# A change to a kernel

A Trainium2 kernel in Tile for eight cores. Each change is traced through the code before it is run; then its result is given, and at the end why.

## The inputs

From the reference program:

~~~python
D_MODEL = 1024
BATCH = 1
SEQ = 512
DEPTH = 1
HEAD_DIM = 64
ROT_DIM = HEAD_DIM // 4
ROPE_THETA = 500000.0
BLOCK = 128
A_Q_HEADS = 16
A_KV_HEADS = 4
A_WINDOW = 128
B_GROUPS = ((128, 1), (512, 4), (2048, 16))
B_NG = len(B_GROUPS)
B_HEADS_PER_GROUP = 4
B_HEADS = B_NG * B_HEADS_PER_GROUP
A_Q_W = A_Q_HEADS * HEAD_DIM
A_KV_W = A_KV_HEADS * HEAD_DIM
B_W = B_HEADS * HEAD_DIM
SPLITS = (A_Q_W, A_Q_W + A_KV_W, A_Q_W + 2 * A_KV_W, A_Q_W + 2 * A_KV_W + B_W, A_Q_W + 2 * A_KV_W + 2 * B_W)
IN_W = A_Q_W + 2 * A_KV_W + 3 * B_W
A_OUT_W = A_Q_W
B_OUT_W = B_HEADS_PER_GROUP * HEAD_DIM
N_BRANCH = 2
D_FF = ((8 * D_MODEL // 3 + 255) // 256) * 256
DN_ALPHA = (2 * DEPTH) ** 0.25
DN_BETA = (8 * DEPTH) ** -0.25
LN_EPS = 1e-5
NEG = -1e30
kernel_name = "hybrid_gated_window_dilated_encoder_layer"
_drawn_inputs = setup_float32
def setup_float32(seed: int = 0) -> dict:
    key = jax.random.key(0)
    ks = jax.random.split(key, 16)
    f32 = jnp.float32
    n = lambda k, shape, sc: jax.random.normal(k, shape, f32) * sc
    x = jax.random.normal(ks[0], (BATCH, SEQ, D_MODEL), f32)
    w_in = n(ks[1], (DEPTH, D_MODEL, IN_W), D_MODEL ** -0.5)
    col_scale = np.ones((IN_W,), np.float32)
    col_scale[SPLITS[1]:SPLITS[2]] = DN_BETA
    col_scale[SPLITS[4]:] = DN_BETA
    w_in = w_in * jnp.asarray(col_scale)
    a_sink = n(ks[2], (DEPTH, A_Q_HEADS), 0.5)
    w_gate = n(ks[3], (DEPTH, D_MODEL, N_BRANCH * D_MODEL), D_MODEL ** -0.5)
    b_gate = n(ks[4], (DEPTH, N_BRANCH * D_MODEL), 0.1)
    w_br_a = n(ks[5], (DEPTH, A_OUT_W, D_MODEL), A_OUT_W ** -0.5)
    w_br_b = n(ks[6], (DEPTH, B_OUT_W, D_MODEL), B_OUT_W ** -0.5)
    w_out = n(ks[7], (DEPTH, D_MODEL, D_MODEL), DN_BETA * D_MODEL ** -0.5)
    ln1_g = 1.0 + n(ks[8], (DEPTH, D_MODEL), 0.02)
    ln1_b = n(ks[9], (DEPTH, D_MODEL), 0.02)
    w_ff_gate = n(ks[10], (DEPTH, D_MODEL, D_FF), D_MODEL ** -0.5)
    w_ff_up = n(ks[11], (DEPTH, D_MODEL, D_FF), D_MODEL ** -0.5)
    w_ff_down = n(ks[12], (DEPTH, D_FF, D_MODEL), DN_BETA * D_FF ** -0.5)
    ln2_g = 1.0 + n(ks[13], (DEPTH, D_MODEL), 0.02)
    ln2_b = n(ks[14], (DEPTH, D_MODEL), 0.02)
    return {"x": x, "w_in": w_in, "a_sink": a_sink, "w_gate": w_gate, "b_gate": b_gate,
            "w_br_a": w_br_a, "w_br_b": w_br_b, "w_out": w_out, "ln1_g": ln1_g, "ln1_b": ln1_b,
            "w_ff_gate": w_ff_gate, "w_ff_up": w_ff_up, "w_ff_down": w_ff_down,
            "ln2_g": ln2_g, "ln2_b": ln2_b}
def setup_float32(seed=0):
    import zlib
    import numpy as np
    out = dict(_drawn_inputs(seed))
    spreads = {}
    factors = {'a_sink': 28.054,
     'w_gate': 5.626,
     'b_gate': 33.163,
     'w_br_a': 2.975,
     'w_br_b': 3.147,
     'ln1_g': 2.879,
     'ln1_b': 2.736,
     'ln2_g': 7.546,
     'ln2_b': 7.888}
    for name, (base, spread) in spreads.items():
        noise = np.random.default_rng([zlib.crc32(name.encode()), seed]).standard_normal(out[name].shape)
        drawn = base * np.exp(spread * noise) if base else spread * noise
        out[name] = __import__('jax').numpy.asarray(drawn.astype(out[name].dtype))
    for name, factor in factors.items():
        out[name] = (out[name] * factor).astype(out[name].dtype)
    return out
def setup_inputs():
    return {k: jnp.asarray(v).astype(jnp.bfloat16) for k, v in setup_float32(0).items()}
~~~

## The kernel

This version passes the check below.

~~~python
import numpy as np
import ml_dtypes
import concourse.bass as bass
from concourse import mybir
BF = mybir.dt.bfloat16
F32 = mybir.dt.float32
AF = mybir.ActivationFunctionType
OP = mybir.AluOpType
AX = mybir.AxisListType
ALL = ("core_a", "core_b", "hbm")
GROUPS = [list(range(8))]
S, D = 512, 1024
ALPHA = 2.0 ** 0.25
EPS = 1e-5
NEG = -1e30
HC = ((0, 128), (256, 96), (128, 128))
ET = mybir.EngineType
ORDER = (
    "PQ RQ RaQ P1 TQ R1 Ra1 P0 EQ T1 P3 R0 Ea1 Ra0 T0 P2 Ea0 Ra3 R3 SA01 R2 Ra2 SA00 T3 Qa0 Ea3 MA01 MA00 XA01 "
    "Q0 XA00 NA01 DA01 NA00 DA00 ZA01 T2 R4 Ra4 Qa1 VA01 Q1 Ea2 ZA00 T4 R5 Ra5 SA11 VA00 SA10 E4 Ea4 O0 MA11 "
    "T5 SA21 W0 Ea5 g00 XA11 E5 MA21 NA11 MA10 XA21 g01 DA11 XA10 NA21 DA21 n00 NA10 SB0 DA10 k00 n01 k01 ZA11 "
    "MB0 ZA21 Gg0 VA11 SA20 VA21 ZA10 MA20 g10 XB0 VA10 NB0 SB1 XA20 DB0 n10 Z0B0 NA20 MB1 Z1B0 DA20 k10 V0B0 "
    "O1 V1B0 ZA20 W1 SA31 VA20 OB0 XB1 g11 MA31 WB0 NB1 XA31 G0 DB1 O2 NA31 n11 Z0B1 DA31 k11 Z1B1 W2 SA30 "
    "V0B1 oB0 YA0 Gg1 MA30 V1B1 XA30 TS NA30 YB0 t10 DA30 ZA31 OB1 t20 ZA30 VA31 WB1 VA30 MX0 O3 m00 m10 W3 "
    "Ko1 WO0 G1 oB1 YA1 r_0 q_0 PM0 YB1 c10 t11 sq0 u_0 t21 ho0 Ko4 MX1 hf0 HT0 m11 e00 e10 m01 Gb0 Ga0 Ko2 "
    "WO1 FE00 r_1 q_1 PM1 FO00 c11 sq1 u_1 FO01 sl00 ho1 hf1 hm00 HT1 FO02 sl01 e01 e11 hm01 Ga1 Gb1 sl02 hm02 "
)
ON_ACT = {"DA00", "DA10", "DA20", "DA31", "W1", "W2", "W3", "WB0"}
EA_DVE = {"Ea0", "Ea2"}
EV_DVE = {("A01", 0), ("A20", 0)}
def input_shard_spec():
    return {
        "w_gate": (None, None, ALL),
        "b_gate": (None, ALL),
        "w_ff_gate": (None, None, ALL),
        "w_ff_up": (None, None, ALL),
        "w_ff_down": (None, ALL, None),
    }
def _tables():
    bf = ml_dtypes.bfloat16
    half = 8
    inv = 500000.0 ** (-np.arange(half, dtype=np.float32) / half)
    ang = np.arange(S, dtype=np.float32)[:, None] * inv[None, :].astype(np.float32)
    c, s = np.cos(ang), np.sin(ang)
    rope = np.concatenate([c, c, -s, s], 1).astype(np.float32)
    rope_nat = rope.reshape(4, 128, 32).transpose(1, 0, 2)
    t_own = lambda p: p + 2 * np.arange(2)[None, :] + 4 * np.arange(128)[:, None]
    rope_own = np.stack([rope[t_own(p)] for p in range(2)])
    q = np.arange(128)[:, None]
    k = np.arange(128)[None, :]
    left = np.where(k >= q, 0.0, NEG)
    right = np.where(k <= q, 0.0, NEG)
    ident = np.eye(128)
    cst = np.concatenate([ident, left, right], 1).astype(bf)
    mb = np.zeros((2, 128, 2, 640), np.float32)
    for par in range(2):
        own = (par + 2 * np.arange(2)[:, None] + 4 * np.arange(128)[None, :])
        for p in range(2):
            t = own[:, 64 * p:64 * p + 64].reshape(128)
            kk = 128 * p + np.arange(384)
            mb[par, :, p, 0:384] = np.where(np.abs(t[:, None] - kk[None, :]) <= 64, 0.0, NEG)
            for e in range(2):
                dt = np.abs(own[e, 64 * p:64 * p + 64][:, None] - own[e][None, :])
                mb[par, e * 64:e * 64 + 64, p, 384:512] = np.where(dt <= 256, 0.0, NEG)
                mb[par, e * 64:e * 64 + 64, p, 512:640] = np.where(dt % 16 == 0, 0.0, NEG)
    mb = mb.reshape(2, 128, 1280).astype(bf)
    m = np.arange(128)
    pair = np.where(m[:, None] % 32 == m[None, :] % 32, 1.0 / D, 0.0).astype(np.float32)
    return rope_nat.reshape(128, 128), rope_own.reshape(2, 128, 64), cst, mb, pair
def kernel(tc, ins, outs):
    nc = tc.nc
    rope_nat_c, rope_own_c, cst_c, mb_c, pair_c = _tables()
    d_rn = nc.inline_tensor(np.ascontiguousarray(rope_nat_c), name="c_rope_nat")
    d_ro = nc.inline_tensor(np.ascontiguousarray(rope_own_c), name="c_rope_own")
    d_cst = nc.inline_tensor(np.ascontiguousarray(cst_c), name="c_cst")
    d_mb = nc.inline_tensor(np.ascontiguousarray(mb_c), name="c_mb")
    d_pair = nc.inline_tensor(np.ascontiguousarray(pair_c), name="c_pair")
    x = ins["x"][0]
    w_in = ins["w_in"][0]
    out = outs[0][0]
    wiv = w_in.rearrange("(j p) c -> p j c", p=128)
    with tc.tile_pool(name="sb", bufs=1) as sb, tc.tile_pool(name="wk", bufs=4) as wk, \
            tc.manual_schedule(engines={ET.PE, ET.Activation, ET.DVE, ET.SP}):
        pid_p = nc.tensor.partition_id()
        pid_g = nc.gpsimd.partition_id()
        cst = sb.tile([128, 384], BF, name="cst")
        ident = cst[:, 0:128]
        nc.sync.dma_start(out=ident, in_=d_cst[:, 0:128])
        xs = [sb.tile([128, 1024], BF, name=f"xs{i}") for i in range(4)]
        for i in range(4):
            nc.sync.dma_start(out=xs[i][:], in_=x[i * 128:(i + 1) * 128, :])
        wa = sb.tile([128, 8, 384], BF, name="wa")
        wo = sb.tile([128, 8, 448], BF, name="wo")
        pid_s = nc.sync.partition_id()
        jj = pid_s // 2
        nc.sync.dma_start(out=wa[:, :, 0:128], in_=wiv[:, :, bass.ds(pid_s * 128, 128)])
        for n, base in enumerate((1024, 2304, 1280, 3072)):
            nc.sync.dma_start(out=wa[:, :, 128 + n * 64:192 + n * 64], in_=wiv[:, :, bass.ds(jj * 64 + base, 64)])
        for n, base in enumerate((1536, 1792, 2048, 2560, 2816, 3328, 3584)):
            nc.sync.dma_start(out=wo[:, :, n * 64:(n + 1) * 64], in_=wiv[:, :, bass.ds(jj * 64 + base, 64)])
        wg = sb.tile([128, 8, 256], BF, name="wg")
        nc.sync.dma_start(out=wg[:], in_=ins["w_gate"][0].rearrange("(j p) c -> p j c", p=128))
        bg = sb.tile([128, 256], BF, name="bg")
        nc.gpsimd.memset(bg[:], 0.0)
        nc.sync.dma_start(out=bg[0:1], in_=ins["b_gate"][:, :])
        mb = sb.tile([128, 2, 640], BF, name="mb")
        nc.sync.dma_start(out=mb[:], in_=d_mb[bass.ds(pid_s % 2, 1)].rearrange("o p (n c) -> p (o n) c", n=2))
        rn = sb.tile([128, 4, 32], F32, name="rn")
        nc.gpsimd.dma_start(out=rn[:], in_=d_rn[:, :].rearrange("p (n c) -> p n c", n=4))
        nc.gpsimd.dma_start(out=cst[:, 128:384], in_=d_cst[:, 128:384])
        ro = sb.tile([128, 2, 32], F32, name="ro")
        par_g = pid_g % 2
        nc.gpsimd.dma_start(out=ro[:], in_=d_ro[bass.ds(par_g, 1)].rearrange("o p (n c) -> p (o n) c", n=2))
        sink = sb.tile([128, 2], BF, name="sink")
        nc.gpsimd.dma_start(
            out=sink[:], in_=ins["a_sink"][0:1, bass.ds(pid_g * 2, 2)].broadcast_to([128, 2]))
        pair = sb.tile([128, 128], F32, name="pair")
        xr = sb.tile([128, 2, 256], BF, name="xr")
        lnp = {nm: sb.tile([128, 256], BF, name=nm) for nm in ("ln1_g", "ln1_b", "ln2_g", "ln2_b")}
        def load_rows():
            for p in range(2):
                nc.sync.dma_start(out=xr[:, p, :],
                                  in_=x[bass.ds(pid_s * 32 + 256 * p, 32), :].rearrange("t (c f) -> c t f", c=4))
            nc.sync.dma_start(out=pair[:], in_=d_pair[:, :])
            for nm, t in lnp.items():
                nc.sync.dma_start(out=t[:],
                                  in_=ins[nm][0:1, :].rearrange("o (c f) -> c o f", c=4).broadcast_to([4, 32, 256]))
        wbb = sb.tile([128, 4, 1024], BF, name="wbb")
        wba = [sb.tile([128, 4, 1024], BF, name=f"wba{i}") for i in range(2)]
        for i in range(2):
            nc.sync.dma_start(out=wba[i][:], in_=ins["w_br_a"][0][i * 512:(i + 1) * 512].rearrange("(j p) c -> p j c", p=128))
        nc.sync.dma_start(out=wbb[0:64], in_=ins["w_br_b"][0].rearrange("(j p) c -> p j c", p=64))
        warm = sb.tile([128, 512], BF, name="warm")
        nc.vector.memset(warm[:], 0.0)
        epst = sb.tile([128, 2], F32, name="epst")
        nc.vector.memset(epst[:, 0:1], 0.0)
        nc.vector.memset(epst[:, 1:2], EPS)
        mhalf = sb.tile([128, 1], F32, name="mhalf")
        nc.vector.memset(mhalf[:], -0.5)
        ones = sb.tile([128, 128], BF, name="ones")
        nc.vector.memset(ones[:], 0.0)
        nc.vector.memset(ones[0:1], 1.0)
        xT = sb.tile([128, 8, 512], BF, name="xT")
        stn = sb.tile([128, 4, 256], BF, name="stn")
        sto = sb.tile([128, 2, 512], BF, name="sto")
        vp = sb.tile([128, 4, 320], BF, name="vp")
        vpB = sb.tile([128, 2, 2, 128], BF, name="vpB")
        nc.vector.memset(sto[:, :, 0:384], 0.0)
        nc.vector.memset(vp[:], 0.0)
        nc.vector.memset(vpB[:], 0.0)
        nc.vector.memset(wbb[64:128], 0.0)
        qaT = sb.tile([128, 2, 512], BF, name="qaT")
        kT = sb.tile([128, 512], BF, name="kT")
        qb0T = sb.tile([128, 2, 128], BF, name="qb0T")
        qbT = sb.tile([128, 2, 2, 2, 128], BF, name="qbT")
        nc.vector.memset(qaT[64:128], 0.0)
        nc.gpsimd.memset(qbT[:], 0.0)
        kbT = sb.tile([128, 2, 128], BF, name="kbT")
        oo = [sb.tile([128, 8, 48], BF, name=f"oo{p}") for p in range(2)]
        rec = [sb.tile([128, 8, 48], BF, name=f"rec{p}") for p in range(2)]
        oBn = [sb.tile([128, 4, 32], BF, name=f"oBn{p}") for p in range(2)]
        gsb = sb.tile([128, 2, 2, 256], BF, name="gsb")
        gtmp = [sb.tile([32, 8, 256], BF, name=f"gtmp{p}") for p in range(2)]
        gq = sb.tile([128, 2, 2, 256], BF, name="gq")
        with tc.tile_pool(name="ps", bufs=2, space=bass.MemoryType.PSUM) as pp:
            NB = {"pj": 2, "S": 3, "PT": 2, "PO": 1}
            def bank(nm="pj", dt=F32, n=512):
                return pp.tile([128, 2048 // (4 if dt == F32 else 2)], dt, name=nm, bufs=NB[nm])
            def keep_warm(n, tag="PO"):
                ps = bank(tag)
                for _ in range(n):
                    nc.tensor.matmul(ps[:], lhsT=warm[:, 0:128], rhs=warm[:], start=True, stop=True)
            keep_warm(8)
            for i in range(4):
                pt = bank(("S", "PT", "S", "PT")[i], dt=BF)
                for k in range(8):
                    nc.tensor.transpose(pt[:, k * 128:(k + 1) * 128], xs[i][:, k * 128:(k + 1) * 128], ident)
                src = pt[:].rearrange("p (k t) -> p k t", k=8)
                dst = xT[:, :, i * 128:(i + 1) * 128]
                nc.vector.tensor_copy(dst[:, 0:4], src[:, 0:4])
                nc.scalar.copy(dst[:, 4:8], src[:, 4:8])
            gps, gth = {}, {}
            dum = wk.tile([128, 2], F32, name="dum")
            def op_g(p, q):
                ps = gps[p, q] = bank("PT")
                lw = xT[:, :, p * 256:(p + 1) * 256].rearrange("p k (m q) -> p k q m", q=2)
                for k in range(8):
                    nc.tensor.matmul(ps[:, 0:256], lhsT=lw[:, k, q], rhs=wg[:, k, :], start=(k == 0), stop=False)
                nc.tensor.matmul(ps[:, 0:256], lhsT=ones[:, :], rhs=bg[:, :], start=False, stop=True)
            def op_n(p, q):
                gth[p, q] = wk.tile([128, 256], F32, name="th", bufs=2)
                nc.scalar.activation(gth[p, q][:], gps[p, q][:, 0:256], AF.Tanh, scale=0.5)
            def op_k(p, q):
                nc.gpsimd.tensor_scalar(gsb[:, p, q], gth[p, q][:], 0.5, 0.5, op0=OP.mult, op1=OP.add)
            def send_g(p):
                with tc.collective(replica_groups=GROUPS, shared_outs=[gtmp[p][:]], sems=1, stream=f"g{p}") as cc:
                    inc = cc.remote_dma_broadcast_einops(gtmp[p][:], gsb[:, p], remote_sem=cc.sems[0],
                                                         rearrange="R (S a) q f -> S (a q) R f")
                    cc.wait_inc(cc.sems[0], inc, acquire=[gtmp[p][:]])
                for cq in range(4):
                    nc.sync.dma_start(out=gq[cq * 32:cq * 32 + 32, p],
                                      in_=gtmp[p][:].rearrange("t (b c) f -> t c b f", b=2)[:, cq])
            def rope(ps, nseg, tab, dests):
                seg = ps[:, 0:nseg * 64].rearrange("p (s d) -> p s d", d=64)
                ta = wk.tile([128, 5, 16], F32, name="ta")
                tb = wk.tile([128, 5, 16], F32, name="tb")
                bc = lambda a, b: tab[:, a:b].unsqueeze(1).broadcast_to([128, nseg, b - a])
                nc.vector.tensor_tensor(ta[:, 0:nseg], seg[:, :, 0:16], bc(0, 16), op=OP.mult)
                nc.vector.tensor_tensor(tb[:, 0:nseg, 0:8], seg[:, :, 8:16], bc(16, 24), op=OP.mult)
                nc.vector.tensor_tensor(tb[:, 0:nseg, 8:16], seg[:, :, 0:8], bc(24, 32), op=OP.mult)
                for sl, dv in dests:
                    nc.vector.tensor_tensor(dv[:, :, 0:16], ta[:, sl], tb[:, sl], op=OP.add)
            def rope_tail(ps, nseg, dests):
                seg = ps[:, 0:nseg * 64].rearrange("p (s d) -> p s d", d=64)
                for sl, dv in dests:
                    nc.scalar.copy(dv[:, :, 16:64], seg[:, sl, 16:64])
            wout = [sb.tile([128, 2, 1024], BF, name=f"wout{i}") for i in range(4)]
            def load_wout(i):
                nc.sync.dma_start(out=wout[i][:], in_=ins["w_out"][0][i * 256:(i + 1) * 256].rearrange("(j p) c -> p j c", p=128))
            load_wout(0)
            load_wout(1)
            load_wout(2)
            wgu = sb.tile([128, 8, 704], BF, name="wgu")
            wfd = sb.tile([128, 3, 1024], BF, name="wfd")
            def load_ff(p):
                if p == 0:
                    nc.gpsimd.tensor_copy(wout[3][0:1, 0, 0:2], oo[0][0:1, 7, 46:48])
                    load_wout(3)
                    load_rows()
                    up = ins["w_ff_up"][0].rearrange("(j p) c -> p j c", p=128)
                    nc.sync.dma_start(out=wgu[:, :, 0:352], in_=ins["w_ff_gate"][0].rearrange("(j p) c -> p j c", p=128))
                    nc.sync.dma_start(out=wgu[:, :, 384:704], in_=up[:, :, 0:320])
                    nc.sync.dma_start(out=wgu[:, :, 352:384], in_=up[:, :, 320:352])
                else:
                    nc.scalar.copy(wfd[0:1, 0, 0:2], rows[1].st[0:1, 0:2])
                    for hc, (o, m) in enumerate(HC):
                        nc.sync.dma_start(out=wfd[0:m, hc, :], in_=ins["w_ff_down"][0][o:o + m])
            pj, tr = {}, {}
            TR = "PT"
            def nat_dests(n):
                return [(slice(0, 2), stn[:, n, 128:256].rearrange("p (h d) -> p h d", d=64))]
            def own_dests(e):
                sv = sto[:, e].rearrange("p (s d) -> p s d", d=64)
                return [(slice(0, 2), sv[:, 1:3]), (slice(2, 5), sv[:, 5:8])]
            def op_PQ():
                ps = pj["q"] = bank()
                for n in range(4):
                    for k in range(8):
                        nc.tensor.matmul(ps[:, n * 128:n * 128 + 128], lhsT=xT[:, k, n * 128:(n + 1) * 128],
                                         rhs=wa[:, k, 0:128], start=(k == 0), stop=(k == 7), skip_group_check=True)
            def op_RQ():
                seg = pj["q"][:].rearrange("p (n s d) -> p n s d", n=4, d=64)
                ta = wk.tile([128, 4, 2, 16], F32, name="taq", bufs=1)
                tb = wk.tile([128, 4, 2, 16], F32, name="tbq", bufs=1)
                bc = lambda a, b: rn[:, :, a:b].unsqueeze(2).broadcast_to([128, 4, 2, b - a])
                nc.vector.tensor_tensor(ta[:], seg[:, :, :, 0:16], bc(0, 16), op=OP.mult)
                nc.vector.tensor_tensor(tb[:, :, :, 0:8], seg[:, :, :, 8:16], bc(16, 24), op=OP.mult)
                nc.vector.tensor_tensor(tb[:, :, :, 8:16], seg[:, :, :, 0:8], bc(24, 32), op=OP.mult)
                dq = stn[:, :, 0:128].rearrange("p n (s d) -> p n s d", d=64)
                nc.vector.tensor_tensor(dq[:, :, :, 0:16], ta[:], tb[:], op=OP.add)
            def op_RaQ():
                nc.scalar.copy(stn[:, :, 0:128].rearrange("p n (s d) -> p n s d", d=64)[:, :, :, 16:64],
                               pj["q"][:].rearrange("p (n s d) -> p n s d", n=4, d=64)[:, :, :, 16:64])
            def op_TQ():
                pt = tr["q"] = bank(TR, dt=BF)
                for n in range(4):
                    nc.tensor.transpose(pt[:, n * 128:(n + 1) * 128], stn[:, n, 0:128], ident)
            def op_EQ():
                for h in range(2):
                    cp(h, qaT[0:64, h], tr["q"][h * 64:h * 64 + 64, 0:512], 0.125)
            def op_P(n):
                ps = pj[n] = bank()
                for k in range(8):
                    nc.tensor.matmul(ps[:, 0:256], lhsT=xT[:, k, n * 128:(n + 1) * 128], rhs=wa[:, k, 128:384],
                                     start=(k == 0), stop=(k == 7))
            def op_R(n):
                if n < 4:
                    rope(pj[n], 2, rn[:, n], nat_dests(n))
                else:
                    rope(pj[n], 5, ro[:, n - 4], own_dests(n - 4))
            def op_Ra(n):
                if n < 4:
                    rope_tail(pj[n], 2, nat_dests(n))
                    nc.scalar.copy(vp[:, n, 64:320].rearrange("p (s d) -> p s d", d=128)[:, :, 0:64],
                                   pj[n][:, 128:256].rearrange("p (s d) -> p s d", d=64))
                else:
                    rope_tail(pj[n], 5, own_dests(n - 4))
                    nc.scalar.copy(vpB[:, n - 4, :, 0:64], pj[n][:, 320:448].rearrange("p (g d) -> p g d", d=64))
            def op_T(n):
                pt = tr[n] = bank(TR, dt=BF)
                if n < 4:
                    nc.tensor.transpose(pt[:, 0:128], stn[:, n, 128:256], ident)
                else:
                    for m in range(4):
                        nc.tensor.transpose(pt[:, m * 128:(m + 1) * 128], sto[:, n - 4, m * 128:(m + 1) * 128], ident)
            def op_E(n):
                act = f"E{n}" in ON_ACT
                e = n - 4
                for h in range(3):
                    dst = qb0T if h == 0 else qbT[:, h - 1, :, e]
                    cp(act, dst[:, :, e * 64:e * 64 + 64],
                       tr[n][:, h * 128:(h + 1) * 128].rearrange("p (q t) -> p q t", q=2), 0.125)
            def op_Ea(n):
                if n < 4:
                    cp(f"Ea{n}" not in EA_DVE, kT[:, n * 128:(n + 1) * 128], tr[n][:, 0:128])
                else:
                    nc.scalar.copy(kbT[:, n - 4], tr[n][:, 384:512])
            par = pid_p % 2
            xo = xT[:].rearrange("q k (v e p) -> q k p e v", e=2, p=2)
            def op_Qa(e):
                pj[4 + e] = bank()
                own_mm(e, 0, 192)
            def op_Q(e):
                own_mm(e, 192, 448)
            def own_mm(e, a, b):
                for k in range(8):
                    nc.tensor.matmul(pj[4 + e][:, a:b], rhs=wo[:, k, a:b], start=(k == 0), stop=(k == 7),
                                     lhsT=xo[:, k, bass.ds(par, 1), e, :].rearrange("q o v -> q (o v)"),
                                     skip_group_check=True)
            class Chain:
                t = None
                def __init__(self):
                    self.pt = {}
            def mk_a(b, h):
                c = Chain()
                lo, hi = max(b - 1, 0), min(b + 1, 3)
                c.nb, c.lo, c.b, c.h = hi - lo + 1, lo, b, h
                c.w = c.nb * 128
                c.kind, c.name = "A", f"A{b}{h}"
                def s():
                    ps = bank("S")
                    w = c.w
                    c.ps = [(ps, w + 1)]
                    nc.tensor.matmul(ps[:, 0:w], lhsT=qaT[:, h, b * 128:(b + 1) * 128],
                                     rhs=kT[:, lo * 128:(hi + 1) * 128], start=True, stop=False, skip_group_check=True)
                    if lo < b:
                        nc.tensor.matmul(ps[:, 0:128], lhsT=ident, rhs=cst[:, 128:256], start=False, stop=False,
                                         skip_group_check=True)
                    if hi > b:
                        nc.tensor.matmul(ps[:, w - 128:w], lhsT=ident, rhs=cst[:, 256:384], start=False, stop=False,
                                         skip_group_check=True)
                    nc.tensor.matmul(ps[:, w:w + 1], lhsT=ident, rhs=sink[:, h:h + 1], start=False, stop=True,
                                     skip_group_check=True)
                c.s = s
                return c
            def mk_b(p):
                c = Chain()
                c.p_, c.nb, c.kind, c.name = p, 5, "B", f"B{p}"
                def s():
                    p0, p1 = bank("S"), bank("S")
                    nc.tensor.matmul(p0[:, 0:384], lhsT=qb0T[:, p], rhs=kT[:, p * 128:p * 128 + 384], start=True,
                                     stop=False)
                    nc.tensor.matmul(p0[:, 0:384], lhsT=ident, rhs=mb[:, p, 0:384], start=False, stop=True)
                    nc.tensor.matmul(p1[:, 0:256], lhsT=ident, rhs=mb[:, p, 384:640], start=True, stop=False,
                                     skip_group_check=True)
                    for g in range(2):
                        for e in range(2):
                            nc.tensor.matmul(p1[:, g * 128:g * 128 + 128], lhsT=qbT[:, g, p, e], rhs=kbT[:, e],
                                             start=False, stop=(g == 1 and e == 1), skip_group_check=True)
                    c.ps = [(p0, 384), (p1, 256)]
                c.s = s
                return c
            def st_max(c):
                c.mx = wk.tile([128, 8], F32, name="mx", bufs=6)
                for i, (ps, w) in enumerate(c.ps):
                    nc.vector.tensor_reduce(c.mx[:, i:i + 1], ps[:, 0:w], axis=AX.X, op=OP.max, negate=True)
                if len(c.ps) == 2:
                    nc.vector.tensor_tensor(c.mx[:, 0:1], c.mx[:, 0:1], c.mx[:, 1:2], op=OP.min)
            def st_exp(c):
                c.p = wk.tile([128, 640], BF, name="pexp", bufs=4)
                o = 0
                for i, (ps, w) in enumerate(c.ps):
                    nc.scalar.activation(c.p[:, o:o + w], ps[:, 0:w], AF.Exp, bias=c.mx[:, 0:1],
                                         accum_out=c.mx[:, 2 + i:3 + i])
                    o += w
            def st_rec(c):
                if len(c.ps) == 2:
                    nc.vector.tensor_tensor(c.mx[:, 2:3], c.mx[:, 2:3], c.mx[:, 3:4], op=OP.add)
                nc.vector.reciprocal(c.mx[:, 4:5], c.mx[:, 2:3])
            def st_dg(c):
                c.dg = wk.tile([128, 128], BF, name="dg")
                cp("D" + c.name in ON_ACT, c.dg[:], ident, c.mx[:, 4:5])
            def st_pt(c, g):
                n = c.nb if c.kind == "A" else 3 - g
                pt = c.pt[g] = bank("PT")
                for m in range(n):
                    nc.tensor.matmul(pt[:, m * 128:(m + 1) * 128], lhsT=c.p[:, (3 * g + m) * 128:(3 * g + m + 1) * 128],
                                     rhs=c.dg[:], start=True, stop=True)
            def st_ev(c, g):
                if c.t is None:
                    c.t = wk.tile([128, 5, 128], BF, name="ptT", bufs=4)
                n = c.nb if c.kind == "A" else 3 - g
                sv = c.pt[g][:, 0:n * 128].rearrange("p (m q) -> p m q", q=128)
                if (c.name, g) in EV_DVE:
                    nc.vector.tensor_copy(c.t[:, 3 * g:3 * g + n], sv)
                else:
                    nc.scalar.copy(c.t[:, 3 * g:3 * g + n], sv)
            def st_pv(c, prev):
                po = c.po = bank("PO")
                if c.kind == "A":
                    for d in (prev, c):
                        for m in range(d.nb):
                            nc.tensor.matmul(po[:, 0:128], lhsT=vp[:, d.lo + m, 64 - 64 * d.h:192 - 64 * d.h],
                                             rhs=d.t[:, m], start=(d.h == 0 and m == 0),
                                             stop=(d.h == 1 and m == d.nb - 1))
                else:
                    for m in range(3):
                        nc.tensor.matmul(po[:, 0:128], lhsT=vp[:, c.p_ + m, 192:320], rhs=c.t[:, m], start=(m == 0),
                                         stop=False, skip_group_check=True)
                    for g in range(2):
                        for e in range(2):
                            nc.tensor.matmul(po[:, e * 64:e * 64 + 64], lhsT=vpB[:, e, g],
                                             rhs=c.t[:, 3 + g, e * 64:e * 64 + 64], start=False, stop=(g == 1),
                                             skip_group_check=True)
            def cp(act, out, in_, scale=None):
                if act:
                    nc.scalar.activation(out, in_, AF.Copy, scale=1.0 if scale is None else scale)
                elif scale is None:
                    nc.vector.tensor_copy(out, in_)
                else:
                    nc.vector.tensor_scalar(out, in_, scale, None, op0=OP.mult)
            def st_oe(c, act):
                if c.kind == "A":
                    p, g = c.b // 2, c.b % 2
                    cp(act, oo[p][:, g * 4:g * 4 + 4, 0:32], c.po[:, 0:128].rearrange("p (s t) -> p s t", t=32))
                else:
                    cp(act, oo[c.p_][:, :, 32:48].rearrange("d s (v e) -> d s e v", e=2),
                       c.po[:, 0:128].rearrange("d (e s v) -> d s e v", e=2, s=8))
            def send_o(p):
                with tc.collective(replica_groups=GROUPS, shared_outs=[rec[p][:]], sems=1, stream=f"o{p}") as cc:
                    inc = cc.remote_dma_broadcast_einops(rec[p][:], oo[p][:], remote_sem=cc.sems[0],
                                                         rearrange="R p S t -> S p R t")
                    cc.wait_inc(cc.sems[0], inc, acquire=[rec[p][:]])
            hmine = [[sb.tile([128, 4, 32], BF, name=f"hmine{p}{h}") for h in range(2)] for p in range(2)]
            hall = [[sb.tile([128, 8, 4, 32], BF, name=f"hall{p}{h}") for h in range(2)] for p in range(2)]
            h1f = sb.tile([128, 2, 256], F32, name="h1f")
            class Row:
                pass
            def rn_r(c, res, y):
                c.st = wk.tile([128, 8], F32, name="st")
                c.r = wk.tile([128, 256], F32, name="lnr", bufs=2)
                nc.vector.scalar_tensor_tensor(c.r[:], res, ALPHA, y, op0=OP.mult, op1=OP.add, accum_out=c.st[:, 0:1])
            def rn_sq(c):
                sq = wk.tile([128, 256], F32, name="lnsq", bufs=2)
                nc.scalar.activation(sq[:], c.r[:], AF.Square, accum_out=c.st[:, 1:2])
            def rn_pm(c, pm):
                c.pm = pm
                nc.tensor.matmul(pm[:, 0:2], lhsT=pair[:], rhs=c.st[:, 0:2], start=True, stop=True)
            def rn_c1(c):
                nc.vector.tensor_tensor(c.st[:, 2:4], c.pm[:, 0:2], epst[:], op=OP.add)
                nc.vector.scalar_tensor_tensor(c.st[:, 4:5], c.st[:, 2:3], c.st[:, 2:3], c.st[:, 3:4], op0=OP.mult,
                                               op1=OP.subtract, reverse1=True)
            def rn_rstd(c):
                nc.gpsimd.tensor_tensor(c.st[:, 6:7], c.st[:, 4:5], mhalf[:], op=OP.pow)
            def rn_u(c, g):
                c.u = wk.tile([128, 256], F32, name="lnu", bufs=2)
                nc.vector.scalar_tensor_tensor(c.u[:], c.r[:], c.st[:, 2:3], g[:], op0=OP.subtract, op1=OP.mult)
            def rn_sum(c, res, y):
                rn_r(c, res, y)
                rn_sq(c)
            def rn_stat(c, pm, g):
                rn_pm(c, pm)
                rn_c1(c)
                rn_rstd(c)
                rn_u(c, g)
            def rn_out(c, b, o):
                nc.vector.scalar_tensor_tensor(o, c.u[:], c.st[:, 6:7], b[:], op0=OP.mult, op1=OP.add)
            rows = [Row(), Row()]
            def op_oB(p, c):
                nc.vector.tensor_copy(oBn[p][:].rearrange("d j (i q) -> d j i q", q=2),
                                      rec[p][:, :, 32:48].rearrange("d (j q) i -> d j i q", q=2))
            def op_YA(p, c):
                c.ya = bank()
                for k in range(8):
                    for cq in range(4):
                        nc.tensor.matmul(c.ya[cq * 32:cq * 32 + 32, 0:256], lhsT=rec[p][:, k, 0:32],
                                         rhs=wba[k // 4][:, k % 4, cq * 256:(cq + 1) * 256],
                                         start=(k == 0), stop=(k == 7), tile_position=(0, cq * 32))
            def op_YB(p, c):
                c.yb = bank()
                for k in range(4):
                    for cq in range(4):
                        nc.tensor.matmul(c.yb[cq * 32:cq * 32 + 32, 0:256], lhsT=oBn[p][:, k, :],
                                         rhs=wbb[:, k, cq * 256:(cq + 1) * 256], start=(k == 0), stop=(k == 3),
                                         tile_position=(0, cq * 32))
            def op_t1(p, c):
                c.t1 = wk.tile([128, 256], BF, name="t1", bufs=2)
                nc.vector.tensor_tensor(c.t1[:], gq[:, p, 0], c.ya[:, 0:256], op=OP.mult)
            def op_t2(p, c):
                c.t2 = wk.tile([128, 256], BF, name="t2", bufs=2)
                nc.vector.tensor_tensor(c.t2[:], gq[:, p, 1], c.yb[:, 0:256], op=OP.mult)
            def op_MX(p, c):
                c.mx = bank("PT")
                c.mT = wk.tile([128, 2, 4, 32], BF, name="mT", bufs=2)
                for t, s0, s1 in ((c.t1, True, False), (c.t2, False, True)):
                    for h in range(2):
                        nc.tensor.matmul(c.mx[:, h * 128:(h + 1) * 128], lhsT=t[:, h * 128:(h + 1) * 128], rhs=ident,
                                         start=s0 and h == 0, stop=s1, skip_group_check=True)
            def op_m0(p, c):
                nc.vector.tensor_copy(c.mT[:, 0], c.mx[:, 0:128].rearrange("p (h t) -> p h t", h=4))
            def op_m1(p, c):
                nc.scalar.copy(c.mT[:, 1], c.mx[:, 128:256].rearrange("p (h t) -> p h t", h=4))
            def op_WO(p, c):
                c.py = bank("S")
                for k in range(8):
                    for cq in range(4):
                        nc.tensor.matmul(c.py[cq * 32:cq * 32 + 32, 0:256], lhsT=c.mT[:, k % 2, k // 2, :],
                                         rhs=wout[k // 2][:, k % 2, cq * 256:(cq + 1) * 256],
                                         start=(k == 0), stop=(k == 7), tile_position=(0, cq * 32))
            def op_r_(p, c):
                rn_r(c, xr[:, p], c.py[:, 0:256])
            def op_q_(p, c):
                rn_sq(c)
                if p == 1:
                    load_ff(1)
            def op_PM(p, c):
                rn_pm(c, bank("S"))
            def op_c1(p, c):
                rn_c1(c)
            def op_sq(p, c):
                rn_rstd(c)
            def op_u_(p, c):
                rn_u(c, lnp["ln1_g"])
            def op_ho(p, c):
                c.h1b = wk.tile([128, 256], BF, name="h1b", bufs=2)
                rn_out(c, lnp["ln1_b"], c.h1b[:])
            def op_HT(p, c):
                c.ht = bank("S", dt=BF)
                for h in range(2):
                    nc.tensor.transpose(c.ht[:, h * 128:(h + 1) * 128], c.h1b[:, h * 128:(h + 1) * 128], ident)
            def op_e0(p, c):
                nc.vector.tensor_copy(hmine[p][0][:],
                                      c.ht[:, 0:128].rearrange("p (k t) -> p k t", k=4))
            def op_e1(p, c):
                nc.scalar.copy(hmine[p][1][:],
                               c.ht[:, 128:256].rearrange("p (k t) -> p k t", k=4))
            F3 = {"oB": op_oB, "YA": op_YA, "YB": op_YB, "t1": op_t1, "t2": op_t2, "MX": op_MX, "m0": op_m0,
                  "m1": op_m1, "WO": op_WO, "r_": op_r_, "q_": op_q_, "PM": op_PM, "c1": op_c1, "sq": op_sq,
                  "u_": op_u_, "ho": op_ho, "HT": op_HT, "e0": op_e0, "e1": op_e1}
            def send_h(p, h):
                with tc.collective(replica_groups=GROUPS, shared_outs=[hall[p][h][:]], sems=1, stream=f"h{p}{h}") as cc:
                    inc = cc.remote_dma_broadcast_einops(hall[p][h][:], hmine[p][h][:], remote_sem=cc.sems[0],
                                                         repeat="R p c t -> S p R c t")
                    cc.wait_inc(cc.sems[0], inc, acquire=[hall[p][h][:]])
            hid = [sb.tile([128, 3, 256], BF, name=f"hid{p}") for p in range(2)]
            pf = [sb.tile([128, 2, 1024], BF, name=f"pf{p}") for p in range(2)]
            rs = [sb.tile([128, 8, 256], BF, name=f"rs{p}") for p in range(2)]
            ot = [sb.tile([128, 256], BF, name=f"ot{p}") for p in range(2)]
            oall = [[sb.tile([128, 8, 256], BF, name=f"oall{p}{i}") for i in range(2)] for p in range(2)]
            acc, sgt = {}, {}
            def ff1_mm(p, hc, hs):
                o, m = HC[hc]
                if hs[0] == 0:
                    acc[p, hc] = (bank("S"), bank())
                for i, ps in enumerate(acc[p, hc]):
                    for h in hs:
                        for k in range(4):
                            flags = dict(start=(h == 0 and k == 0), stop=(h == 1 and k == 3))
                            if i == 0 or m == 128:
                                f = o + 384 * i
                                nc.tensor.matmul(ps[:, 0:256], lhsT=wgu[:, 2 * k + h, f:f + 128],
                                                 rhs=hall[p][h][:, :, k, :], **flags)
                            else:
                                for t in range(2):
                                    nc.tensor.matmul(ps[t * 64:t * 64 + 64, 0:128], lhsT=wgu[:, 2 * k + h, 640:704],
                                                     rhs=hall[p][h][:, 4 * t:4 * t + 4, k, :],
                                                     tile_position=(0, t * 64), **flags)
            def ff1_sl(p, hc):
                m = HC[hc][1]
                sgt[p, hc] = wk.tile([128, 256], BF, name="sg", bufs=2)
                nc.scalar.activation(sgt[p, hc][0:m], acc[p, hc][0][0:m, 0:256], AF.Silu)
            def ff1_hm(p, hc):
                sg, (x_, y) = sgt[p, hc], acc[p, hc]
                if HC[hc][1] == 128:
                    nc.vector.tensor_tensor(hid[p][:, hc], sg[:], y[:, 0:256], op=OP.mult)
                    return
                for t in range(2):
                    nc.vector.tensor_tensor(hid[p][0:64, hc, t * 128:t * 128 + 128], sg[0:64, t * 128:t * 128 + 128],
                                            y[t * 64:t * 64 + 64, 0:128], op=OP.mult)
                nc.vector.tensor_tensor(hid[p][64:96, hc], sg[64:96], x_[96:128, 0:256], op=OP.mult)
            def ff1(p, hc):
                ff1_mm(p, hc, (0, 1))
                ff1_sl(p, hc)
                ff1_hm(p, hc)
            def ff2(p, nh):
                pss = [bank(("PT", "S")[nh]) for _ in range(2)]
                for hc, (o, m) in enumerate(HC):
                    lw = hid[p][0:m, hc].rearrange("p (m q) -> p q m", q=2)
                    for q in range(2):
                        nc.tensor.matmul(pss[q][:], lhsT=lw[:, q], rhs=wfd[0:m, hc, nh * 512:(nh + 1) * 512],
                                         start=(hc == 0), stop=(hc == 2))
                nc.vector.tensor_copy(pf[p][:, 0, nh * 512:(nh + 1) * 512], pss[0][:])
                nc.scalar.copy(pf[p][:, 1, nh * 512:(nh + 1) * 512], pss[1][:])
            def ff2q(p, cq, tag):
                for q in range(2):
                    ps = bank(tag)
                    for hc, (o, m) in enumerate(HC):
                        lw = hid[p][0:m, hc].rearrange("p (m q) -> p q m", q=2)
                        nc.tensor.matmul(ps[:, 0:256], lhsT=lw[:, q], rhs=wfd[0:m, hc, cq * 256:(cq + 1) * 256],
                                         start=(hc == 0), stop=(hc == 2))
                    (nc.vector.tensor_copy, nc.scalar.copy)[q](pf[p][:, q, cq * 256:(cq + 1) * 256], ps[:, 0:256])
            def send_f(p):
                with tc.collective(replica_groups=GROUPS, shared_outs=[rs[p][:]], sems=1, stream=f"r{p}") as cc:
                    inc = 0
                    for cq in range(4):
                        inc += cc.remote_dma_broadcast_einops(
                            rs[p][cq * 32:cq * 32 + 32], pf[p][:, :, cq * 256:(cq + 1) * 256], remote_sem=cc.sems[0],
                            rearrange="R (S a) q f -> S (a q) R f")
                    cc.wait_inc(cc.sems[0], inc, acquire=[rs[p][:]])
            def ln2_sum(p):
                c = rows2[p]
                ps = bank("PO")
                for r_ in range(8):
                    nc.tensor.matmul(ps[:, 0:256], lhsT=ident, rhs=rs[p][:, r_, :], start=(r_ == 0), stop=(r_ == 7))
                rn_sum(c, h1f[:, p], ps[:, 0:256])
            rows2 = [Row(), Row()]
            ysum = sb.tile([128, 256], F32, name="ysum")
            def ln2_part(p, a, b):
                nc.vector.tensor_reduce(ysum[:, a:b], rs[p][:, :, a:b].rearrange("p r c -> p c r"), axis=AX.X, op=OP.add)
            def ln2_out(p, c):
                rn_out(c, lnp["ln2_b"], ot[p][:])
                for i in range(2):
                    hv = slice(i * 64, i * 64 + 64)
                    with tc.collective(replica_groups=GROUPS, shared_outs=[oall[p][i][hv]], sems=1,
                                       stream=f"f{p}{i}") as cc:
                        inc = cc.remote_dma_broadcast_einops(oall[p][i][hv], ot[p][hv], remote_sem=cc.sems[0],
                                                             repeat="R p f -> S p R f")
                        cc.wait_inc(cc.sems[0], inc, acquire=[oall[p][i][hv]])
            def store(p):
                for cq in range(4):
                    eng = nc.sync if cq % 2 == 0 or p == 0 else nc.scalar
                    eng.dma_start(
                        out=out[256 * p:256 * p + 256, cq * 256:(cq + 1) * 256].rearrange("(r l) f -> l r f", r=8),
                        in_=oall[p][cq // 2][cq * 32:cq * 32 + 32])
            ch = {c.name: c for c in [mk_a(b, h) for b in range(4) for h in range(2)] + [mk_b(e) for e in range(2)]}
            for o in ORDER.split():
                if o[:2] in F3:
                    p = int(o[2])
                    F3[o[:2]](p, rows[p])
                elif o[:2] in ("FE", "FO"):
                    p, hc = int(o[2]), int(o[3])
                    ff1_mm(p, hc, (0,) if o[1] == "E" else (1,) if hc == 0 else (0, 1))
                elif o[:2] == "sl":
                    ff1_sl(int(o[2]), int(o[3]))
                elif o[:2] == "hm":
                    ff1_hm(int(o[2]), int(o[3]))
                elif o[:2] == "hf":
                    rn_out(rows[int(o[2])], lnp["ln1_b"], h1f[:, int(o[2])])
                elif o[:2] in ("Ga", "Gb"):
                    send_h(int(o[2]), "ab".index(o[1]))
                elif o[:2] == "Gg":
                    send_g(int(o[2]))
                elif o[0] in "gnk":
                    {"g": op_g, "n": op_n, "k": op_k}[o[0]](int(o[1]), int(o[2]))
                elif o[0] == "G":
                    send_o(int(o[1]))
                    if o == "G0":
                        load_ff(0)
                elif o[-1] == "Q":
                    {"PQ": op_PQ, "RQ": op_RQ, "RaQ": op_RaQ, "TQ": op_TQ, "EQ": op_EQ}[o]()
                elif o == "TS":
                    nc.scalar.activation(dum[:], epst[:], AF.Silu)
                elif o[0] == "K":
                    keep_warm(int(o[2:]), "pj" if o[1] == "j" else "PO")
                elif o[1:] in ch and o[0] != "O" and o[0] != "W":
                    c = ch[o[1:]]
                    {"S": lambda c: c.s(), "M": st_max, "X": st_exp, "N": st_rec, "D": st_dg,
                     "Z": lambda c: st_pt(c, 0), "V": lambda c: st_ev(c, 0)}[o[0]](c)
                elif o[0] in "ZV":
                    (st_pt if o[0] == "Z" else st_ev)(ch[o[2:]], int(o[1]))
                elif o[0] in "OW":
                    c = ch[o[1:]] if o[1] == "B" else ch[f"A{o[1]}1"]
                    if o[0] == "O":
                        st_pv(c, None if c.kind == "B" else ch[f"A{o[1]}0"])
                    else:
                        st_oe(c, o in ON_ACT)
                else:
                    n = int(o[-1])
                    {"P": op_P, "Q": op_Q, "Qa": op_Qa, "R": op_R, "Ra": op_Ra, "T": op_T, "E": op_E, "Ea": op_Ea}[o[:-1]](n)
            ff1(1, 0)
            ff2(0, 0)
            ff2(0, 1)
            send_f(0)
            ff1(1, 1)
            ln2_part(0, 0, 128)
            ff1(1, 2)
            ln2_part(0, 128, 256)
            ff2(1, 0)
            c0, c1 = rows2
            rn_sum(c0, h1f[:, 0], ysum[:])
            ff2q(1, 2, "S")
            ff2q(1, 3, "pj")
            send_f(1)
            rn_stat(c0, bank("PO"), lnp["ln2_g"])
            ln2_out(0, c0)
            keep_warm(4)
            ln2_sum(1)
            rn_stat(c1, bank("PO"), lnp["ln2_g"])
            ln2_out(1, c1)
            store(0)
            store(1)
~~~

## The check

Each version is built for the chip and then run in the instruction-level simulator with its race detector on. The run must end, and the outputs must be finite and agree with the reference within bounds. A version can fail by a data race, a semaphore race, a deadlock, NaN or inf, wrong values, a read of memory that it has not written, or a refusal by the build. The simulator fills memory that was never written with NaN and refuses most reads of bytes that still belong to an earlier tile. Tile gives a tile its slot at its first write; tiles of one tag take their slots in the order in which the code first writes them, while other ready work may be reordered; a deadlock over slots is found when the kernel is built.

## Change 1, to the kernel above

~~~diff
--- before.py
+++ after.py
@@ -16,18 +16,19 @@
 HC = ((0, 128), (256, 96), (128, 128))
 ET = mybir.EngineType
 ORDER = (
-    "PQ RQ RaQ P1 TQ R1 Ra1 P0 EQ T1 P3 R0 Ea1 Ra0 T0 P2 Ea0 Ra3 R3 SA01 R2 Ra2 SA00 T3 Qa0 Ea3 MA01 MA00 XA01 "
-    "Q0 XA00 NA01 DA01 NA00 DA00 ZA01 T2 R4 Ra4 Qa1 VA01 Q1 Ea2 ZA00 T4 R5 Ra5 SA11 VA00 SA10 E4 Ea4 O0 MA11 "
-    "T5 SA21 W0 Ea5 g00 XA11 E5 MA21 NA11 MA10 XA21 g01 DA11 XA10 NA21 DA21 n00 NA10 SB0 DA10 k00 n01 k01 ZA11 "
-    "MB0 ZA21 Gg0 VA11 SA20 VA21 ZA10 MA20 g10 XB0 VA10 NB0 SB1 XA20 DB0 n10 Z0B0 NA20 MB1 Z1B0 DA20 k10 V0B0 "
-    "O1 V1B0 ZA20 W1 SA31 VA20 OB0 XB1 g11 MA31 WB0 NB1 XA31 G0 DB1 O2 NA31 n11 Z0B1 DA31 k11 Z1B1 W2 SA30 "
-    "V0B1 oB0 YA0 Gg1 MA30 V1B1 XA30 TS NA30 YB0 t10 DA30 ZA31 OB1 t20 ZA30 VA31 WB1 VA30 MX0 O3 m00 m10 W3 "
-    "Ko1 WO0 G1 oB1 YA1 r_0 q_0 PM0 YB1 c10 t11 sq0 u_0 t21 ho0 Ko4 MX1 hf0 HT0 m11 e00 e10 m01 Gb0 Ga0 Ko2 "
-    "WO1 FE00 r_1 q_1 PM1 FO00 c11 sq1 u_1 FO01 sl00 ho1 hf1 hm00 HT1 FO02 sl01 e01 e11 hm01 Ga1 Gb1 sl02 hm02 "
+    "PQ RQ RaQ P2 P1 R2 Ra2 T2 P0 Ea2 Ra1 R1 T1 Qa0 Ea1 Ra0 R0 TQ Qa1 EQ Q0 T0 Q1 R4 Ea0 Ra4 SA00 R5 Ra5 T4 "
+    "SA01 E4 P3 MA00 Ea4 MA01 XA00 T5 Ra3 NA00 DA00 SA11 XA01 R3 ZA00 SA10 VA00 NA01 g00 MA11 Ea5 DA01 E5 MA10 "
+    "XA11 T3 ZA01 XA10 Ea3 SB0 VA01 NA10 n00 NA11 DA10 k00 DA11 O0 MB0 ZA10 W0 ZA11 VA10 SA20 g01 VA11 XB0 "
+    "MA20 XA20 SB1 NB0 DB0 n01 NA20 k01 DA20 Z1B0 Z0B0 MB1 V1B0 O1 Gg0 V0B0 ZA20 SA21 VA20 W1 g10 MA21 XB1 "
+    "XA21 OB0 NB1 SA30 WB0 g11 NA21 DB1 MA30 G0 DA21 XA30 n10 NA30 SA31 DA30 Z1B1 k10 oB0 n11 YA0 MA31 V1B1 "
+    "k11 XA31 Gg1 TS NA31 DA31 Z0B1 t10 ZA21 YB0 VA21 V0B1 O2 t20 ZA30 MX0 W2 VA30 OB1 m00 m10 ZA31 WO0 WB1 "
+    "VA31 O3 r_0 W3 q_0 G1 PM0 c10 sq0 oB1 Ko2 YA1 u_0 hf0 ho0 YB1 t11 HT0 t21 e10 e00 Gb0 Ko2 MX1 Ga0 m01 m11 "
+    "Ko2 WO1 FE00 r_1 q_1 PM1 FO00 c11 sq1 u_1 FO01 sl00 ho1 hf1 hm00 HT1 FO02 e11 e01 sl01 Gb1 Ga1 hm01 sl02 "
+    "hm02 "
 )
-ON_ACT = {"DA00", "DA10", "DA20", "DA31", "W1", "W2", "W3", "WB0"}
-EA_DVE = {"Ea0", "Ea2"}
-EV_DVE = {("A01", 0), ("A20", 0)}
+ON_ACT = {"DA01", "DA10", "DA20", "DA21", "DA30", "DB1", "E4", "E5", "W0", "W2", "W3", "WB0"}
+EA_DVE = {"Ea1", "Ea2", "Ea3"}
+EV_DVE = {("A01", 0), ("A11", 0), ("A21", 0)}
 def input_shard_spec():
     return {
         "w_gate": (None, None, ALL),
@@ -118,13 +119,14 @@
         xr = sb.tile([128, 2, 256], BF, name="xr")
         lnp = {nm: sb.tile([128, 256], BF, name=nm) for nm in ("ln1_g", "ln1_b", "ln2_g", "ln2_b")}
         def load_rows():
+            nc.gpsimd.tensor_copy(xr[0:1, 0, 0:2], vp[0:1, 0, 64:66])
             for p in range(2):
-                nc.sync.dma_start(out=xr[:, p, :],
-                                  in_=x[bass.ds(pid_s * 32 + 256 * p, 32), :].rearrange("t (c f) -> c t f", c=4))
-            nc.sync.dma_start(out=pair[:], in_=d_pair[:, :])
+                nc.gpsimd.dma_start(out=xr[:, p, :],
+                                    in_=x[bass.ds(pid_g * 32 + 256 * p, 32), :].rearrange("t (c f) -> c t f", c=4))
+            nc.gpsimd.dma_start(out=pair[:], in_=d_pair[:, :])
             for nm, t in lnp.items():
-                nc.sync.dma_start(out=t[:],
-                                  in_=ins[nm][0:1, :].rearrange("o (c f) -> c o f", c=4).broadcast_to([4, 32, 256]))
+                nc.gpsimd.dma_start(out=t[:],
+                                    in_=ins[nm][0:1, :].rearrange("o (c f) -> c o f", c=4).broadcast_to([4, 32, 256]))
         wbb = sb.tile([128, 4, 1024], BF, name="wbb")
         wba = [sb.tile([128, 4, 1024], BF, name=f"wba{i}") for i in range(2)]
         for i in range(2):
@@ -216,7 +218,7 @@
                     nc.scalar.copy(dv[:, :, 16:64], seg[:, sl, 16:64])
             wout = [sb.tile([128, 2, 1024], BF, name=f"wout{i}") for i in range(4)]
             def load_wout(i):
-                nc.sync.dma_start(out=wout[i][:], in_=ins["w_out"][0][i * 256:(i + 1) * 256].rearrange("(j p) c -> p j c", p=128))
+                (nc.gpsimd if i == 3 else nc.sync).dma_start(out=wout[i][:], in_=ins["w_out"][0][i * 256:(i + 1) * 256].rearrange("(j p) c -> p j c", p=128))
             load_wout(0)
             load_wout(1)
             load_wout(2)
@@ -224,13 +226,10 @@
             wfd = sb.tile([128, 3, 1024], BF, name="wfd")
             def load_ff(p):
                 if p == 0:
-                    nc.gpsimd.tensor_copy(wout[3][0:1, 0, 0:2], oo[0][0:1, 7, 46:48])
-                    load_wout(3)
-                    load_rows()
                     up = ins["w_ff_up"][0].rearrange("(j p) c -> p j c", p=128)
-                    nc.sync.dma_start(out=wgu[:, :, 0:352], in_=ins["w_ff_gate"][0].rearrange("(j p) c -> p j c", p=128))
-                    nc.sync.dma_start(out=wgu[:, :, 384:704], in_=up[:, :, 0:320])
-                    nc.sync.dma_start(out=wgu[:, :, 352:384], in_=up[:, :, 320:352])
+                    nc.gpsimd.dma_start(out=wgu[:, :, 0:352], in_=ins["w_ff_gate"][0].rearrange("(j p) c -> p j c", p=128))
+                    nc.gpsimd.dma_start(out=wgu[:, :, 384:704], in_=up[:, :, 0:320])
+                    nc.gpsimd.dma_start(out=wgu[:, :, 352:384], in_=up[:, :, 320:352])
                 else:
                     nc.scalar.copy(wfd[0:1, 0, 0:2], rows[1].st[0:1, 0:2])
                     for hc, (o, m) in enumerate(HC):
@@ -650,12 +649,14 @@
                     send_h(int(o[2]), "ab".index(o[1]))
                 elif o[:2] == "Gg":
                     send_g(int(o[2]))
+                    if o == "Gg1":
+                        load_ff(0)
                 elif o[0] in "gnk":
                     {"g": op_g, "n": op_n, "k": op_k}[o[0]](int(o[1]), int(o[2]))
                 elif o[0] == "G":
                     send_o(int(o[1]))
                     if o == "G0":
-                        load_ff(0)
+                        load_wout(3)
                 elif o[-1] == "Q":
                     {"PQ": op_PQ, "RQ": op_RQ, "RaQ": op_RaQ, "TQ": op_TQ, "EQ": op_EQ}[o]()
                 elif o == "TS":
@@ -676,6 +677,10 @@
                         st_oe(c, o in ON_ACT)
                 else:
                     n = int(o[-1])
+                    if o == "Ra0":
+                        op_Ra(0)
+                        load_rows()
+                        continue
                     {"P": op_P, "Q": op_Q, "Qa": op_Qa, "R": op_R, "Ra": op_Ra, "T": op_T, "E": op_E, "Ea": op_Ea}[o[:-1]](n)
             ff1(1, 0)
             ff2(0, 0)
~~~

### Trace

1. Hunks in order.
 - `ORDER` is rewritten. This touches tags `pj` (2), `S` (3), `PT` (2), `PO` (1), and `mx` (6), `pexp`, `dg`, `ptT` (4 each).
 - `ON_ACT`, `EA_DVE`, `EV_DVE` move some copies between ScalarE and VectorE.
 - `load_rows` moves from `nc.sync` to `nc.gpsimd`, with a small `vp`-to-`xr` copy in front; `pid_s` becomes `pid_g`.
 - `load_wout(3)` goes to `nc.gpsimd`.
 - `load_ff(0)` loses its `wout[3]` copy and two calls; the `wgu` loads go to `nc.gpsimd`.
 - `Gg1` now calls `load_ff(0)`, `G0` calls `load_wout(3)`, and `Ra0` calls `load_rows()`.

2. Projections, tag `pj`. The writes come as PQ, P2, P1, P0, Qa0, Qa1, P3.
 - P1 takes PQ's bank after `RQ RaQ`; P0 takes P2's after `R2 Ra2`; Qa0 takes P1's after `Ra1 R1`; Qa1 takes P0's after `Ra0 R0`; P3 comes after `R4 Ra4`. Live tiles never exceed 2.
 - Q0 now follows Qa1, a different bank. Its `start=(k == 0)` clears bits over its whole bank, but Qa0's group in that bank has already had its `stop`. The Trainium skill's PSUM page says that bits and not data are cleared, so columns 0:192 survive.
 - R4 and R5 come after Q0 and Q1, so all 448 columns are written.

3. Is any transpose or score read early?
 - T2, T1 and T0 each follow their R and Ra. T3 follows `Ra3` and `R3`. TQ follows RQ and RaQ, T4 follows R4/Ra4, and T5 follows R5/Ra5.
 - SA00 and SA01 read `kT[:, 0:256]`, written by Ea0 and Ea1, and `qaT`, written by EQ; all come earlier. SA11 and SA10 read up to 384, with Ea2 done. SA20 reads 128:512, and Ea3 comes before it.
 - SB0 reads `qb0T`, `qbT` and `kbT`; E4, Ea4, Ea5 and E5 all precede it. Nothing is read unwritten.

4. Tag `PT`, two slots. The early writes are T2, T1, TQ, T0, T4, T5, ZA00, g00, T3, ZA01.
 - TQ follows Ea2, T0 follows Ea1, T4 follows EQ, T5 follows Ea0, and ZA00 follows E4 and Ea4.
 - At g00, T5 is still held until `Ea5` and `E5`, but ZA00's slot was let go by VA00.
 - T3 takes T5's slot after E5.
 - At ZA01, g00 is unread (n00 comes later) and T3 is unread (`Ea3` comes later). Both slots are held in program order. Is that a cycle?

5. Following ZA01's wait by engine.
 - Ea3 is in `EA_DVE`. VectorE order there is R3, NA01, MA11, MA10, Ea3, VA01. MA10 needs SA10, and Ea3 needs T3; both sit ahead of ZA01 on TensorE. NA01 needs XA01, which needs SA01 and MA01. So Ea3 runs without ZA01 and frees a slot.
 - If the slot were g00's instead: ScalarE order is Ea5, DA01, E5, XA11, XA10, n00. VA01 is in `EV_DVE`, so it is not in front of n00. XA10 needs MA10. That also runs without ZA01.
 - TensorE stalls for a while, and no cycle forms.

6. The rest of `PT`.
 - ZA10 and ZA11 come after VA01 and n00. g01 comes after VA10. Z1B0 and Z0B0 come after VA11 and n01.
 - ZA20 follows V1B0 and V0B0, g10 has a free slot, and g11 follows VA20. Z1B1 follows n10, Z0B1 follows V1B1 and n11, and ZA21 has the other slot.
 - ZA30 follows VA21 and V0B1, MX0 has the other slot, and ZA31 follows VA30, m00 and m10. MX1 is last. Every one has a slot.
 - `Z1B0` before `Z0B0` is harmless: `c.pt` is keyed by `g`, and `st_ev` creates `c.t` on whichever V comes first.

7. Tag `S`.
 - SA00, SA01 and SA11 fill three; SA10 follows XA00. SB0 needs two, after XA01, XA11 and XA10. SA20 is the third; SB1 follows XB0 and XA20. SA21 is the third again; SA30 follows XB1 and XA21; SA31 has room.
 - WO0, PM0 and HT0 follow. At FO02 the live banks are FO01's and HT1's, leaving one. Its `pj` partner takes the bank freed by hm00.

8. Tag `PO`: O0/W0, O1/W1, OB0/WB0, O2/W2, OB1/WB1, O3/W3, then the Ko calls. Each reader precedes the next writer.

9. The four-slot SBUF tags at their tightest point.
 - Before Z0B1, `dg` holds DB1, DA21, DA30 and DA31: exactly 4, since ZA20 has released DA20.
 - `pexp` holds B1, A21, A30 and A31: exactly 4.
 - `ptT` peaks at A20, A21 and B1 before O2, then B1 and A30, and after OB1 A30 and A31, at most.
 - `mx` stays under 6, since each is released by its D.

10. Chain order. For each of A00 to A31 and B0, B1 the tokens run S, M, X, N, D, Z, V, O. For instance `XA31 … NA31 DA31 … ZA31 … VA31 O3` and `XB1 … NB1 … DB1 … Z1B1 … V1B1 Z0B1 … V0B1 … OB1`.
 - Sends: G0 follows W0, W1 and WB0, the writers of `oo[0]`; G1 follows W2, WB1 and W3. Gg0 follows k00 and k01; Gg1 follows k10 and k11. Gb0 follows e10 and Ga0 follows e00; Gb1 and Ga1 follow e11 and e01.

11. Engine moves. E4 and E5 on ScalarE become `AF.Copy` with scale 0.125, PSUM to bf16 SBUF. Ea1 and Ea3 become VectorE reads of bf16 PSUM; the PSUM page allows reads of any dtype. DA01, DA21, DA30 and DB1 use a `[128,1]` scale, the same form as DA10.

12. `load_rows` at `Ra0`.
 - `op_Ra(0)` has just written `vp[:, 0, 64:128]`, so `vp[0:1, 0, 64:66]` is defined. Both operands are SBUF, which GpSimd may use.
 - The DMA then overwrites `xr`, an ordering Tile tracks from both writes. The row offset `pid_g * 32 + 256 * p` holds a GpSimd value on a GpSimd DMA; at most 224 + 256 + 32 = 512, in bounds.
 - `pair` is F32 to F32 and `lnp` bf16 to bf16, so no cast. Zero steps are on the source, and the DMA page allows a source to repeat.
 - Readers include r_0, PM0, u_0, hf0 and ho0, all later. The `continue` skips only the second dispatch of Ra0.

13. `wout[3]` and `wgu`.
 - The removed copy was the first write of `wout[3]`; the DMA fills the whole tile, so nothing is left unwritten. WO0 comes after `G0`.
 - `wgu` ranges 0:352, 384:704 and 352:384 cover all 704 columns; FE00 comes after `Gg1`.
 - Each gate or up load has 128 × 8 = 1024 runs, about 64 per engine over 16 engines. The Trainium skill's hang guide warns of the Pool queue's descriptor carveout but gives no count that this passes.
 - Could a GpSimd wait block these? The order of sends stays Gg0, G0, Gg1, G1. No send depends on `wgu`, `wout[3]` or `xr` until after G1, apart from queueing. What the collective emits on GpSimd is not printed.

14. Tail. `load_ff(1)` at q_1 still reads `rows[1].st` after r_1 and q_1. `hf0` and `ho0` follow u_0 and sq0. After hm02 the code is unchanged and starts with all `S` and `pj` banks released.

15. The riskiest place is ZA01 with both `PT` slots held. It closes through `Ea3` in `EA_DVE`, whose VectorE predecessors need only TensorE work issued before ZA01. The riskiest new access is the GpSimd read of `vp`, closed by `op_Ra(0)` just before `load_rows()`. No fault remains on the printed lines; a pass is expected, with some doubt over the unprinted GpSimd queue handling.

Verdict before the run: it passes the check (chance of passing: 84 in 100).

### Result

The version passed the check.

## Why change 1 passed

A near version read memory that it had not written, or went out of bounds:

~~~text
concourse.bass_interp.WorkerFailure: Worker process crashed during simulation: 1 (exit code 1), 2 (exit code 1), 3 (exit code 1), 4 (exit code 1), 5 (exit code 1), 6 (exit code 1), 7 (exit code 1), 8 (exit code 1)
Worker 1 raised RuntimeError: Attempt to read data for sbuf tensor stn_169 (id: 33) accessed memory that's uninitialized
(The other workers' errors are in this exception's `raised`, and on stderr.)
~~~

From that version to this one:

~~~diff
--- before.py
+++ after.py
@@ -120,5 +120,5 @@
         lnp = {nm: sb.tile([128, 256], BF, name=nm) for nm in ("ln1_g", "ln1_b", "ln2_g", "ln2_b")}
         def load_rows():
-            nc.gpsimd.tensor_copy(xr[0:1, 0, 0:2], stn[0:1, 0, 128:130])
+            nc.gpsimd.tensor_copy(xr[0:1, 0, 0:2], vp[0:1, 0, 64:66])
             for p in range(2):
                 nc.gpsimd.dma_start(out=xr[:, p, :],
~~~

The most fragile place is the small copy that opens `load_rows()`. The loop calls `load_rows()` right after `op_Ra(0)`, and the new `ORDER` reads `Ra0 R0`, so `op_R(0)` has not been issued yet.

The near version copied `stn[0:1, 0, 128:130]`. For tile 0, `rope_tail` writes `dv[:, :, 16:64]`, which is columns 144:192 and 208:256 of `stn`. Columns 128:144 and 192:208 come only from `rope` in `R0`. No memset covers `stn`, so columns 128:130 were unwritten. The message names `stn_169` as uninitialized; it prints no instruction, but the copy is the reader: that line alone differs, and the version that reads `vp` there instead passes.

The passing line reads `vp[0:1, 0, 64:66]`. `nc.vector.memset(vp[:], 0.0)` defines those bytes early, and `op_Ra(0)` writes columns 64:128 and 192:256 just before the call. The copy is therefore defined and still follows a late write. Its value is irrelevant, since the DMA then fills all of `xr`.

The deciding rule is the check's own: unwritten memory may as a rule not be read. The order comes from the code. The near version was not run on a chip.

The trace in hindsight. The forecast was right. Step 12 decided it: it paired `vp[0:1, 0, 64:66]` with the columns that `op_Ra(0)` writes. Step 12 did not mention that `Ra0` precedes `R0`, nor the earlier memset of `vp`. Step 13 rested on unprinted lines for what the collectives emit on GpSimd, and on no stated count for the descriptor carveout. The result settles both in the simulator only, and shows no cycle at `ZA01`.

To carry over. When a dummy read used to delay loads moves within a reordered schedule, check that the exact columns read are written by an operation before the new call, not merely that the tile's other columns are.
